# A change to a kernel

A Trainium2 kernel in Tile. Each change is traced through the code before it is run; then its result is given, and at the end why.

## The inputs

From the reference program:

~~~python
D_MODEL = 2048
BATCH = 1
SEQ = 512
DEPTH = 1
N_META = 16
BLOCK = 128
N_PAD = BLOCK - N_META
WINDOW = 128
ATT_HEADS = 16
ATT_KV_HEADS = 4
ATT_GROUP = ATT_HEADS // ATT_KV_HEADS
ATT_HEAD_DIM = D_MODEL // 32
ATT_WIDTH = ATT_HEADS * ATT_HEAD_DIM
ATT_KV_WIDTH = ATT_KV_HEADS * ATT_HEAD_DIM
ML_HEADS = 4
ML_V_DIM = D_MODEL // 8
ML_QK_DIM = ML_V_DIM // 2
ML_WIDTH = ML_HEADS * ML_V_DIM
ML_QK_WIDTH = ML_HEADS * ML_QK_DIM
CONV_WIDTH = 4
GATE_SOFTCAP = 15.0
IN_SIZES = (ATT_WIDTH, ATT_KV_WIDTH, ATT_KV_WIDTH,
            ML_QK_WIDTH, ML_QK_WIDTH, ML_WIDTH,
            ML_WIDTH, ML_HEADS, ML_HEADS)
IN_COLS = sum(IN_SIZES)
MIX_WIDTH = ATT_WIDTH + ML_WIDTH
D_FF = 4 * D_MODEL
N_BUCKETS = 32
MAX_DISTANCE = 128
EPS = 1e-6
NEG = -1e30
kernel_name = "hymba_swa_sink_mlstm_sqrelu"
_drawn_inputs = setup_inputs
def setup_inputs(seed: int = 0) -> dict:
    key = jax.random.key(seed)
    ks = jax.random.split(key, 16)
    f32 = jnp.float32
    nrm = lambda k, shape, s: jax.random.normal(k, shape, f32) * s
    return {
        "x": nrm(ks[0], (BATCH, SEQ, D_MODEL), 1.0),
        "meta_tokens": nrm(ks[1], (N_META, D_MODEL), 1.0),
        "w_in": nrm(ks[2], (DEPTH, D_MODEL, IN_COLS), D_MODEL ** -0.5),
        "conv_w": nrm(ks[3], (DEPTH, CONV_WIDTH, 2 * ML_QK_WIDTH), CONV_WIDTH ** -0.5),
        "conv_b": nrm(ks[4], (DEPTH, 2 * ML_QK_WIDTH), 0.01),
        "b_igate": nrm(ks[5], (DEPTH, ML_HEADS), 0.1),
        "b_fgate": jnp.linspace(3.0, 6.0, ML_HEADS, dtype=f32)[None] + nrm(ks[6], (DEPTH, ML_HEADS), 0.1),
        "attn_sinks": nrm(ks[7], (DEPTH, ATT_HEADS), 0.5),
        "rel_bias": nrm(ks[8], (N_BUCKETS, ATT_HEADS), 0.5),
        "mh_norm": 1.0 + nrm(ks[9], (DEPTH, ML_WIDTH), 0.02),
        "w_out": nrm(ks[10], (DEPTH, MIX_WIDTH, D_MODEL), MIX_WIDTH ** -0.5),
        "norm_mix": 1.0 + nrm(ks[11], (DEPTH, D_MODEL), 0.02),
        "norm_mlp": 1.0 + nrm(ks[12], (DEPTH, D_MODEL), 0.02),
        "w_up": nrm(ks[13], (DEPTH, D_MODEL, D_FF), D_MODEL ** -0.5),
        "w_down": nrm(ks[14], (DEPTH, D_FF, D_MODEL), D_FF ** -0.5),
        "norm_final": 1.0 + nrm(ks[15], (D_MODEL,), 0.02),
    }
def setup_inputs(seed=0):
    import zlib
    import numpy as np
    out = dict(_drawn_inputs(seed))
    spreads = {}
    factors = {'conv_b': 64.0,
     'b_igate': 25.133,
     'attn_sinks': 185.72,
     'mh_norm': 64.652,
     'norm_mix': 4.198,
     'norm_mlp': 10.885,
     'norm_final': 20.753}
    for name, (base, spread) in spreads.items():
        noise = np.random.default_rng([zlib.crc32(name.encode()), seed]).standard_normal(out[name].shape)
        drawn = base * np.exp(spread * noise) if base else spread * noise
        out[name] = __import__('jax').numpy.asarray(drawn.astype(out[name].dtype))
    for name, factor in factors.items():
        out[name] = (out[name] * factor).astype(out[name].dtype)
    return out
~~~

## The kernel

This version passes the check below. Parts that the changes do not touch are left out, as marked.

~~~python
import math
from contextlib import ExitStack
import numpy as np
import concourse.bass as bass
import concourse.tile as tile
from concourse import mybir
from concourse._compat import with_exitstack
F32 = mybir.dt.float32
F32R = mybir.dt.float32r
AF = mybir.ActivationFunctionType
ALU = mybir.AluOpType
PSUM = bass.MemoryType.PSUM
DRAM = bass.MemoryType.DRAM
P = 128
D = 2048
KT = D // P
SEQ = 512
NB = SEQ // P
META = 16
TOK = META + SEQ
HALF = TOK // 2
HEADS = 16
KV = 4
GRP = 4
HD = 64
MH = 4
MV = 256
FF = 8192
NBUCKET = 32
MAXDIST = 128
EPS = 1e-6
NEG = -1e30
NA0 = 4
WARM = 5
QB = 2
NQ = FF // P // 2
HTOK = SEQ // 2
NS_ = 3
MAN = {mybir.EngineType.PE}
ORDER = (0, 1, 3, 4, 6, 5, 2)
VL = 384
VM = 144
Q0, K0, V0, MQ0, MK0, MV0, MO0, G0 = 0, 1024, 1280, 1536, 2048, 2560, 3584, 4608
C_GMIX, C_GMLP, C_MH, C_CW, C_CB, C_SINK, C_GB, C_II = 0, 16, 32, 40, 72, 80, 96, 104
C_ID, C_TRI, C_MASK, C_ONE = 112, 240, 368, 496
C_N = 624
def q_columns():
    cols = []
    for ct in range(8):
        p, g = divmod(ct, GRP)
        for half in range(2):
            h = (2 * p + half) * GRP + g
            cols += list(range(h * HD, (h + 1) * HD))
    return np.array(cols)
def distance_onehot():
    exact = NBUCKET // 2
# ... lines 57 to 70 left out
def hybrid_layer(ctx, tc, io, out):
    nc = tc.nc
    pe, act, dve, pool, sync = nc.tensor, nc.scalar, nc.vector, nc.gpsimd, nc.sync
    cpool = ctx.enter_context(tc.tile_pool(name="cpool", bufs=1))
    wpool = ctx.enter_context(tc.tile_pool(name="wpool", bufs=3))
    xpool = ctx.enter_context(tc.tile_pool(name="xpool", bufs=1))
    gps = ctx.enter_context(tc.tile_pool(name="gps", bufs=4, space=PSUM))
    aps = ctx.enter_context(tc.tile_pool(name="aps", bufs=4, space=PSUM))
    dpool = ctx.enter_context(tc.tile_pool(name="dpool", bufs=1, space=DRAM))
    def bank(shape=(P, 512)):
        return gps.tile(list(shape), F32, tag="g", name="g")
    def abank(shape=(P, 512)):
        return aps.tile(list(shape), F32, tag="a", name="a")
    def xslot(i, shape):
        return xpool.tile(list(shape), F32R, tag=f"s{i}", name=f"s{i}")
    cst = cpool.tile([P, C_N], F32, name="cst")
# ... lines 87 to 94 left out
    mhalf = cpool.tile([P, 8], F32, name="mhalf")
    pool.memset(mhalf[:], -0.5)
    def split(dst_hi, dst_lo, src):
        act.copy(dst_hi, src)
        dve.tensor_tensor(out=dst_lo, in0=src, in1=dst_hi.bitcast(F32), op=ALU.subtract)
    def raw_tile():
        return wpool.tile([P, 2048], F32, tag="raw", name="raw", bufs=2)
    def hi_lo():
        hi = wpool.tile([P, 1024], F32R, tag="whi", name="whi")
        lo = wpool.tile([P, 1024], F32R, tag="wlo", name="wlo")
        return hi, lo
    def units(src):
        raw = raw_tile()
        sync.dma_start(out=raw[:], in_=src)
        for u in range(2):
            hi, lo = hi_lo()
            split(hi[:], lo[:], raw[:, u * 1024 : (u + 1) * 1024])
            yield hi, lo
    def rsqrt_mean(ssq, n, name, width, eps=None):
        v = cpool.tile([P, width], F32, name=name)
        if eps is None:
            pool.tensor_scalar(out=v[:], in0=ssq, scalar1=1.0 / n, scalar2=EPS, op0=ALU.mult, op1=ALU.add)
        else:
            pool.tensor_scalar(out=v[:], in0=ssq, scalar1=1.0 / n, scalar2=None, op0=ALU.mult)
            pool.tensor_tensor(out=v[:], in0=v[:], in1=eps, op=ALU.add)
        pool.tensor_tensor(out=v[:], in0=v[:], in1=mhalf[:, :width], op=ALU.pow)
        return v
    b1 = ExitStack()
    bpool = b1.enter_context(tc.tile_pool(name="bpool", bufs=1))
    qa = [bpool.tile([P, GRP, SEQ], F32, name=f"qa{p}") for p in range(2)]
    mq = bpool.tile([P, MH, SEQ], F32, name="mq")
    mk = bpool.tile([P, MH, TOK], F32, name="mk")
    rbc = bpool.tile([P, TOK], F32, name="rbc")
    xh, xl = [None] * KT, [None] * KT
    wtile = iter(range(64))
    def gemm_wide(bank=bank):
        ps = [bank((P, HALF)) for _ in range(2)]
        for u, (hi, lo) in enumerate(units(io["w1"][next(wtile)])):
# ... lines 133 to 142 left out
    def gemm_real():
        ps = bank()
        for u, (hi, lo) in enumerate(units(io["w1"][next(wtile)])):
            for j in range(8):
                kt = 8 * u + j
                wh, wl = hi[:, j * P : (j + 1) * P], lo[:, j * P : (j + 1) * P]
                xhr, xlr = xh[kt][:, META:], xl[kt][:, META:]
                pe.matmul(ps[:], wh, xhr, start=kt == 0, stop=False)
                pe.matmul(ps[:], wh, xlr, start=False, stop=False)
                pe.matmul(ps[:], wl, xhr, start=False, stop=kt == KT - 1)
        return ps
    groups = [(0, 1), (1, 1)] + [(k, 2) for k in range(2, KT, 2)]
    with tc.tile_pool(name="a0", bufs=1) as a0:
        ps0 = [bank() for _ in range(NA0)]
        warm = a0.tile([P, 256], F32, name="warm", tag="dg")
        dve.memset(warm[:], 0.0)
        act.copy(mhalf[:, :1], mhalf[:, 1:2])
        for _ in range(WARM):
            pe.matmul(ps0[0][:, :256], warm[:, :P], warm[:], start=True, stop=True)
        ssq = cpool.tile([P, NB + 1], F32, name="ssq")
        pool.memset(ssq[:], 1.0)
        def square_sums(b):
            n = P if b < NB else META
            xt = a0.tile([P, D], F32, name="xtok", bufs=2)
            sync.dma_start(out=xt[:n], in_=io["x"][b * P : (b + 1) * P] if b < NB else io["meta"])
            act.activation(xt[:n], xt[:n], AF.Square, accum_out=ssq[:n, b : b + 1])
        for k0, kn in groups:
            xr = a0.tile([P, kn, TOK], F32, name=f"xr{k0}")
# ... lines 171 to 201 left out
        dg = a0.tile([P, NB + 1, P], F32, name="dg", tag="dg")
# ... lines 203 to 211 left out
        rb = a0.tile([P, HEADS], F32, name="rb")
# ... lines 213 to 215 left out
        oh = a0.tile([P, VL + VM], F32, name="oh")
        sync.dma_start(out=oh[:], in_=io["oh"])
        vec = a0.tile([HEADS, VL + VM], F32, name="vec")
# ... lines 219 to 222 left out
        vdram = dpool.tile([HEADS, VL + VM], F32, name="vdram")
        sync.dma_start(out=vdram[:], in_=vec[:])
    def evac_q(ps, ct):
        p, g = divmod(ct, GRP)
        dve.scalar_tensor_tensor(
            out=qa[p][:, g], in0=ps[:], scalar=HD**-0.5, in1=rbc[:, META:], op0=ALU.mult, op1=ALU.mult
        )
    for ct in range(NA0):
        evac_q(ps0[ct], ct)
    def scale_rows(dst, ps):
        for s in range(2):
            sl = slice(s * HALF, (s + 1) * HALF)
            dve.tensor_tensor(out=dst[:, sl], in0=ps[s][:], in1=rbc[:, sl], op=ALU.mult)
    attn = ExitStack()
    apool = attn.enter_context(tc.tile_pool(name="apool", bufs=1, reuse_waits="tile"))
    vtok = apool.tile([P, NB, KV * HD], F32, name="vtok")
    vm = apool.tile([P, GRP, P], F32, name="vm")
    kz = {}
    def k_tile(p, ps):
        ks = apool.tile([P, TOK], F32, name="ks", tag="kv_t", bufs=1)
        scale_rows(ks, ps)
        for half in range(2):
            own, other = slice(half * HD, half * HD + HD), slice((1 - half) * HD, (1 - half) * HD + HD)
            zh, zl = (apool.tile([P, 832], F32R, name=f"kz{half}{i}") for i in range(2))
# ... lines 247 to 257 left out
    def v_tile(p):
        ps = gemm_wide()
        vs = apool.tile([P, TOK], F32, name="vs", tag="kv_t", bufs=1)
        vx = apool.tile([P, GRP, P], F32, name="vx", tag="pt", bufs=4)
# ... lines 262 to 276 left out
    def load_bias(p):
        b0 = apool.tile([P, 2 * GRP, 144], F32, name="b0")
        bb = apool.tile([P, 2 * GRP, 272], F32, name="bb")
        h0 = 2 * p * GRP
        W = VL + VM
        base = vdram[:]
        def win(off, pstep, n):
            return bass.AP(
                tensor=base.tensor, offset=base.offset + h0 * W + off,
                ap=[[pstep, P], [W, 2 * GRP], [1, n]],
            )
# ... lines 288 to 292 left out
    def attend(p, n):
# ... lines 294 to 297 left out
        pm = apool.tile([P, 2, GRP, META], F32, name="pm")
        m0 = 0 if n == 0 else 2 * P
        for half in range(2):
            kv = 2 * p + half
            pr = apool.tile([P, GRP, width], F32, name="pr", tag="pr", bufs=2)
            st = apool.tile([P, 5, GRP], F32, name="st", tag="st", bufs=4)
            mx, mn, es, den, rec = (st[:, i] for i in range(5))
            own, other = slice(half * HD, half * HD + HD), slice((1 - half) * HD, (1 - half) * HD + HD)
            qs = apool.tile([P, GRP, P], F32R, name="qs", tag="qs", bufs=QB)
# ... lines 307 to 339 left out
        for half in range(2):
# ... lines 341 to 343 left out
            own_t = apool.tile([P, GRP, P], F32, name="pt", tag="pt", bufs=4)
# ... lines 345 to 347 left out
            else:
                prev_t = apool.tile([P, GRP, P], F32, name="pt", tag="pt", bufs=4)
# ... lines 350 to 353 left out
                pts.append((own_t, prev_t))
        def keys(i, first, last):
            for half in range(2):
                c = (2 * p + half) * HD
                pe.matmul(
                    o[half * HD : half * HD + HD], vtok[:, n - i, c : c + HD],
                    pts[half][i][:].rearrange("p a b -> p (a b)"), start=first, stop=last,
                )
        def meta_keys(last):
            t = abank((P, P))
            pe.transpose(t[:], pm[:].rearrange("p a b c -> p (a b c)"), ident)
            pt = apool.tile([P, P], F32, name="pt", tag="pt", bufs=4)
            act.copy(pt[:], t[:])
            for g in range(GRP):
                pe.matmul(
                    o[:, g * P : (g + 1) * P], vm[:, g], pt[:], start=False, stop=last and g == GRP - 1
                )
# ... lines 371 to 375 left out
    def conv_tile(c):
        ps = gemm_wide()
        r = bpool.tile([P, TOK + 3], F32, name="cr", tag="cr", bufs=2)
        y = bpool.tile([P, TOK], F32, name="cy", tag="cy", bufs=1)
# ... lines 380 to 401 left out
    NS = NB + 1
    gt = {}
    def gate_tile():
        gr = bpool.tile([P, KT * 8], F32, name="gr")
        gw = bpool.tile([P, KT, 16], F32R, name="gw")
# ... lines 407 to 410 left out
        ps = [bank((P, HALF)) for _ in range(2)]
# ... lines 412 to 418 left out
        g16 = bpool.tile([16, TOK], F32, name="g16", tag="cy", bufs=1)
# ... lines 420 to 427 left out
        G = bpool.tile([P, NS, 8], F32, name="G")
# ... lines 429 to 436 left out
        def small(name):
            return bpool.tile([P, NS, MH], F32, name=name)
        li, lf, t1, t2, z, z2, acc = (small(f"gt{i}") for i in range(7))
# ... lines 440 to 463 left out
        b_, cb, wc, eb = (bpool.tile([P, NS * MH], F32, name=n) for n in ("gb_", "gcb", "gwc", "geb"))
# ... lines 465 to 471 left out
    def open_mlstm(mpool):
        ml["pool"] = mpool
        ml["v"] = mpool.tile([P, NB, MH, MV + 1], F32, name="mv1")
        ml["vm"] = mpool.tile([META, MH, MV + 1], F32, name="mvm")
        ml["C"] = mpool.tile([P, MH, MV + 1], F32, name="C")
        dve.memset(ml["v"][:, :, :, MV:], 1.0)
        dve.memset(ml["vm"][:, :, MV:], 1.0)
    def mv_tile(c):
        h, half = divmod(c, 2)
        ps = gemm_wide()
        vs = ml["pool"].tile([P, TOK], F32, name="mvs", bufs=1)
        scale_rows(vs, ps)
        t = abank((P, NB, P))
        for b in range(NB):
            pe.transpose(t[:, b], vs[:, META + b * P : META + (b + 1) * P], ident)
        act.copy(ml["v"][:, :, h, half * P : (half + 1) * P], t[:])
        t = abank((META, P))
        pe.transpose(t[:], vs[:, :META], ident)
        act.copy(ml["vm"][:, h, half * P : (half + 1) * P], t[:])
    def state_update(s):
# ... lines 492 to 496 left out
        kw = ml["pool"].tile([P, MH, P], F32, name="kw", bufs=1)
        v = ml["vm"] if s == 0 else ml["v"][:, s - 1]
        C = ml["C"]
# ... lines 500 to 512 left out
    def mlstm_block(n):
# ... lines 514 to 517 left out
        db = mp.tile([P, MH, P], F32, name="db", bufs=1)
# ... lines 519 to 525 left out
        e = mp.tile([P, MH, P], F32, name="e", bufs=1)
        qs = mp.tile([P, MH, P], F32, name="qs", bufs=1)
# ... lines 528 to 539 left out
        num = mp.tile([P, MH, MV + 1], F32, name="num", bufs=1)
        st = mp.tile([P, 3, MH], F32, name="mst", bufs=2)
        junk = mp.tile([P, MV], F32, name="mjunk", bufs=1)
# ... lines 543 to 574 left out
    def hm_raw(c):
        h, half = divmod(c, 2)
        return mk[:, h, META:] if half else mq[:, h]
    def mo_evac(c, ps):
        g = ml["pool"].tile([P, SEQ], F32, name=f"mo{c}")
        dve.tensor_tensor(out=g[:], in0=ps[:], in1=rbc[:, META:], op=ALU.mult)
        act.activation(g[:], g[:], AF.Sigmoid)
        return g
# ... lines 583 to 599 left out
    open_mlstm(mls.enter_context(tc.tile_pool(name="mpool", bufs=1, reuse_waits="tile")))
# ... lines 601 to 609 left out
    for kt in range(KT):
        ah[kt], al[kt] = xslot(2 * kt, (P, SEQ)), xslot(2 * kt + 1, (P, SEQ))
        if kt < 8:
            src = qa[kt // GRP][:, kt % GRP]
        else:
            c = kt - 8
            src = gates[c][:]
            dve.scalar_tensor_tensor(
                out=src, in0=hm_raw(c), scalar=mhn[:, c : c + 1], in1=src, op0=ALU.mult, op1=ALU.mult
            )
        split(ah[kt][:], al[kt][:], src)
    mls.close()
    b1.close()
    NJ = 4
    KQ = KT // 2
    hd = [[dpool.tile([P, 512], F32, name=f"hd{j}_{b}") for b in range(NB)] for j in range(NJ)]
    fdram = [dpool.tile([P, 4 * HTOK], F32, name=f"fd{i}") for i in range(NQ)]
    ssh = cpool.tile([P, NB, NJ], F32, name="ssh")
    def square_sum(junk, b, j, src):
        act.activation(junk, src, AF.Square, accum_out=ssh[:, b, j : j + 1])
    def tok_gemm(ps, stat, hi, lo, kts, first, last):
        for j, kt in enumerate(kts):
            wh, wl = hi[:, j * 512 : (j + 1) * 512], lo[:, j * 512 : (j + 1) * 512]
            for b in range(NB):
                a, c = stat(kt, b)
                pe.matmul(ps[b][:], a, wh, start=kt == first, stop=False)
                pe.matmul(ps[b][:], a, wl, start=False, stop=False)
                pe.matmul(ps[b][:], c, wh, start=False, stop=kt == last)
    def mix_stat(kt, b):
        t = slice(b * P, (b + 1) * P)
        return ah[kt][:, t], al[kt][:, t]
    b2s = ExitStack()
    b2 = b2s.enter_context(tc.tile_pool(name="b2", bufs=1, reuse_waits="tile"))
    yh, yl = {}, {}
    for p in ORDER:
        for j in range(2):
            yh[p, j] = b2.tile([P, 2, HTOK], F32R, name=f"yh{p}_{j}")
            yl[p, j] = b2.tile([P, 2, HTOK], F32R, name=f"yl{p}_{j}")
    def sum_tile():
        return b2.tile([P, 1024], F32, name="s", tag="s", bufs=NS_)
    def operand(src):
        w = hi_lo()
        split(w[0][:], w[1][:], src)
        return w
    def w_sum(dst, in0, in1, op):
        dve.tensor_tensor(out=dst[:], in0=in0, in1=in1, op=op)
    def up_quad(quad):
        raws = []
        for i in range(2):
            if quad % 2:
                raw = b2b.tile([P, 2048], F32, name=f"raw{i}")
            else:
                raw = raw_tile()
            sync.dma_start(out=raw[:], in_=io["w3"][quad, i])
            raws.append(raw)
        x11, x12 = raws[0][:, :1024], raws[0][:, 1024:]
        x22, x21 = raws[1][:, :1024], raws[1][:, 1024:]
        s1, s2, s3, s4 = (sum_tile() for _ in range(4))
        nb = abank if quad % 2 else bank
        pa, pb, pc = (nb((P, 2, HTOK)) for _ in range(3))
        pd = nb((P, HTOK))
        def product(p, w, out, q0=0, q1=KQ):
            for q in range(q0, q1):
                wh, wl = (t[:, q * P : (q + 1) * P] for t in w)
                ah_, al_ = yh[p, q // 2][:, q % 2], yl[p, q // 2][:, q % 2]
                pe.matmul(out, wh, ah_, start=q == 0, stop=False)
                pe.matmul(out, wh, al_, start=False, stop=False)
                pe.matmul(out, wl, ah_, start=False, stop=q == KQ - 1)
        pp2, pp6 = pa[:, 1], pd[:]
        if quad == 0:
            pp2, pp6 = pp6, pp2
            w_sum(s1, x21, x22, ALU.add)
            w_sum(s2, s1[:], x11, ALU.subtract)
            w_sum(s4, x12, s2[:], ALU.subtract)
            early = [(p, operand(src), o) for p, src, o in ((0, x11, pa[:, 0]), (1, x12, pp2), (2, s4[:], pc[:, 1]))]
            yield
            product(*early[0], 0, 2)
            yield
            for (p, w, o), q0 in zip(early, (2, 0, 0)):
                product(p, w, o, q0, KQ - 2)
            yield
            for p, w, o in early:
                product(p, w, o, KQ - 2, KQ)
            product(4, operand(s1[:]), pb[:, 1])
            product(3, operand(x22), pc[:, 0])
            w_sum(s3, x11, x21, ALU.subtract)
            product(6, operand(s3[:]), pb[:, 0])
            product(5, operand(s2[:]), pp6)
        else:
            product(0, operand(x11), pa[:, 0])
            product(1, operand(x12), pp2)
            product(3, operand(x22), pc[:, 0])
            w_sum(s1, x21, x22, ALU.add)
            w_sum(s2, s1[:], x11, ALU.subtract)
            product(4, operand(s1[:]), pb[:, 1])
            w_sum(s3, x11, x21, ALU.subtract)
            product(6, operand(s3[:]), pb[:, 0])
            w_sum(s4, x12, s2[:], ALU.subtract)
            product(5, operand(s2[:]), pp6)
            product(2, operand(s4[:]), pc[:, 1])
        d = b2b.tile([P, 4, HTOK], F32, name="d", bufs=2)
        sb = b2b.tile([P, HTOK], F32, name="sb")
        u2 = b2b.tile([P, 1, HTOK], F32, name="u2")
        u = b2b.tile([P, 2, HTOK], F32, name="u")
        act.copy(sb[:], pa[:, 0])
        dve.tensor_tensor(out=d[:, 0], in0=sb[:], in1=pp2, op=ALU.add)
        dve.tensor_tensor(out=u2[:, 0], in0=sb[:], in1=pp6, op=ALU.add)
        dve.tensor_tensor(out=u[:], in0=u2[:].to_broadcast([P, 2, HTOK]), in1=pb[:], op=ALU.add)
        dve.tensor_tensor(out=d[:, 3], in0=u[:, 0], in1=pb[:, 1], op=ALU.add)
        dve.tensor_tensor(out=d[:, 1:3], in0=u[:], in1=pc[:], op=ALU.add)
        flat = d[:].rearrange("p a b -> p (a b)")
        if quad < NQ - 1:
            act.activation(d[:], d[:], AF.Relu)
            act.activation(d[:], d[:], AF.Square)
            act.dma_start(out=fdram[quad][:], in_=flat)
        else:
            dve.scalar_tensor_tensor(out=d[:], in0=d[:], scalar=0.0, in1=d[:], op0=ALU.max, op1=ALU.mult)
            pool.dma_start(out=fdram[quad][:], in_=flat)
    first_quad = up_quad(0)
    with tc.tile_pool(name="b2a", bufs=1, reuse_waits="tile") as b2a:
        for j in range(NJ):
            cols = slice(j * 512, (j + 1) * 512)
            ps = [bank() for _ in range(NB)]
            hs = []
            for r in range(4):
                for u, (hi, lo) in enumerate(units(io["w2"][j, r])):
                    k0 = 4 * r + 2 * u
                    tok_gemm(ps, mix_stat, hi, lo, (k0, k0 + 1), 0, KT - 1)
                hs.append(b2a.tile([P, 512], F32, name=f"hs{r}", bufs=2))
                sync.dma_start(out=hs[r][:], in_=io["x"][r * P : (r + 1) * P, cols])
                if j > 0:
                    pool.tensor_scalar(
                        out=hs[r][:], in0=hs[r][:], scalar1=sc[:, r : r + 1], scalar2=1.0, op0=ALU.mult, op1=ALU.mult
                    )
            y = b2a.tile([P, 4, SEQ], F32, name="y")
            if j == 0:
# ... lines 746 to 753 left out
                epss = cpool.tile([P, NB], F32, name="epss")
# ... lines 755 to 765 left out
            def transposes(i, bs):
                for b in bs:
                    pe.transpose(ts[i][:, b], hs[b][:, i * P : (i + 1) * P], ident)
# ... lines 769 to 790 left out
            t1, t2, t4 = (b2a.tile([P, 2, HTOK], F32, name=f"t{i}")[:] for i in range(3))
# ... lines 792 to 804 left out
    ss2 = cpool.tile([P, NB], F32, name="ss2")
    dve.tensor_reduce(out=ss2[:], in_=ssh[:], op=ALU.add, axis=mybir.AxisListType.X)
    rstd2 = rsqrt_mean(ss2[:], D, "rstd2", NB, epss[:])
    r2 = cpool.tile([P, NB], F32, name="r2")
    pool.tensor_tensor(out=r2[:], in0=rstd2[:], in1=rstd2[:], op=ALU.mult)
    pool.tensor_tensor(out=r2[:], in0=r2[:], in1=sc[:], op=ALU.mult)
    with tc.tile_pool(name="b2b", bufs=1, reuse_waits="tile") as b2b:
        for _ in first_quad:
            pass
        for quad in range(1, NQ):
            for _ in up_quad(quad):
                pass
    b2s.close()
    NC = 8
    FK = FF // P // NC
    FQ = FK // 2
    PLAIN = (0, 1, 7, 3)
    SUMS = (2, 4, 5, 6)
    b3f = ctx.enter_context(tc.tile_pool(name="b3f", bufs=1, reuse_waits="tile"))
    b3r = ctx.enter_context(tc.tile_pool(name="b3r", bufs=1, reuse_waits="tile"))
    b3 = ctx.enter_context(tc.tile_pool(name="b3", bufs=1, reuse_waits="tile"))
    banks = iter(range(1 << 20))
    unit = {}
    xplain, xsums = (14, 15, 0, 1, 2, 3, 4, 5), range(6, 14)
    def gbank(shape=(P, 512)):
        return (bank, abank)[next(banks) // 4 % 2](shape)
    def f_unit(c, pair, f, src):
        shape = (P, 2, HTOK)
        i = 4 * pair + (PLAIN if f in PLAIN else SUMS).index(f)
        if f in PLAIN and c % 2:
            hi, lo = (b3r.tile(list(shape), F32R, name=f"r{i}_{n}") for n in range(2))
        else:
            slot = (xplain if f in PLAIN else xsums)[i]
            hi, lo = (xslot(2 * slot + n, shape) for n in range(2))
        unit[c, pair, f] = hi, lo
        split(hi[:], lo[:], src)
    frs = {}
    def f_load(c, pair):
        if c == pair == 0:
            fr = raw_tile()[:].rearrange("p (u a b) -> p u a b", u=2, a=4)
        else:
            fr = b3f.tile([P, 2, 4, HTOK], F32, name="fr", bufs=2)[:]
        frs[c, pair] = fr
        for u in range(2):
            (sync if c or pair == 0 else pool).dma_start(
                out=fr[:, u].rearrange("p a b -> p (a b)"), in_=fdram[c * FQ + 2 * pair + u][:]
            )
    def f_plain(c, pair):
        for f, i in zip(PLAIN, range(4)):
            f_unit(c, pair, f, frs[c, pair][:, :, i])
    def f_sums(c, pair):
        a11, a12, a21, a22 = (frs[c, pair][:, :, i] for i in range(4))
        s1, s2 = (b3.tile([P, 2, HTOK], F32, name=f"fs{i}")[:] for i in range(2))
        dve.tensor_tensor(out=s1, in0=a21, in1=a22, op=ALU.add)
        dve.tensor_tensor(out=s2, in0=s1, in1=a11, op=ALU.subtract)
        dve.tensor_tensor(out=a12, in0=a12, in1=s2, op=ALU.subtract)
        dve.tensor_tensor(out=a21, in0=a11, in1=a21, op=ALU.subtract)
        for f, src in ((2, a12), (4, s1), (5, s2), (6, a21)):
            f_unit(c, pair, f, src)
    raws_ = iter(range(1, 1 << 20))
    def raw3(src):
        raw = raw_tile() if next(raws_) % 3 < 2 else b3f.tile([P, 2048], F32, name="raw3")
        sync.dma_start(out=raw[:], in_=src)
        return raw
    def add_block(c, j, d):
        for b in range(NB):
            act.activation(d[:, b], d[:, b], AF.Copy, scale=r2[:, b : b + 1])
            pool.dma_start(out=hd[j][b][:], in_=d[:, b], accum_op=ALU.add)
    def f_stat(c, kt, b):
        t = slice(b % 2 * P, b % 2 * P + P)
        q = kt // 2
        hi, lo = unit[c, q // 2, ((0, 1), (7, 3))[b // 2][kt % 2]]
        return hi[:, q % 2, t], lo[:, q % 2, t]
    def down_classic(c, j, done):
        def stat(kt, b):
            return f_stat(c, kt, b)
        ps = [gbank() for _ in range(NB)]
        for r in range(2):
            raw = raw3(io["w4c"][c, j - 2, r])
            for u in range(2):
                hi, lo = operand(raw[:, u * 1024 : (u + 1) * 1024])
                k0 = 4 * r + 2 * u
                tok_gemm(ps, stat, hi, lo, (k0, k0 + 1), 0, FK - 1)
        done(c, j, ps)
    def classic_done(c, j, ps):
        d = b3.tile([P, NB, 512], F32, name="d", bufs=2)
        for b in range(NB):
            act.activation(d[:, b], ps[b][:], AF.Copy, scale=r2[:, b : b + 1])
            pool.dma_start(out=hd[j][b][:], in_=d[:, b], accum_op=ALU.add)
    def down_seven(c, j, done):
        raws = [raw3(io["w4w"][c, j, i]) for i in range(2)]
        y11, y21 = raws[0][:, :1024], raws[0][:, 1024:]
        y22, y12 = raws[1][:, :1024], raws[1][:, 1024:]
        t1, t2, t3, t4 = (b3.tile([P, 1024], F32, name="s", tag="s", bufs=NS_) for _ in range(4))
        ps = {}
        def product(p, w):
            ps[p] = gbank((P, 2, HTOK))
            wh, wl = w
            for t in range(2):
                for q in range(FQ):
                    hi, lo = unit[c, q // 2, p]
                    cols = slice(q * HTOK, (q + 1) * HTOK)
                    a, a2 = (x[:, q % 2, t * P : (t + 1) * P] for x in (hi, lo))
                    pe.matmul(ps[p][:, t], a, wh[:, cols], start=q == 0, stop=False)
                    pe.matmul(ps[p][:, t], a, wl[:, cols], start=False, stop=False)
                    pe.matmul(ps[p][:, t], a2, wh[:, cols], start=False, stop=q == FQ - 1)
        product(0, operand(y11))
        product(1, operand(y21))
        product(2, operand(y22))
        w_sum(t1, y12, y11, ALU.subtract)
        w_sum(t2, y22, t1[:], ALU.subtract)
        product(4, operand(t1[:]))
        w_sum(t3, y22, y12, ALU.subtract)
        product(5, operand(t2[:]))
        w_sum(t4, y21, t2[:], ALU.subtract)
        product(6, operand(t3[:]))
        product(3, operand(t4[:]))
        d = b3.tile([P, NB, 512], F32, name="d", bufs=2)
        sb = b3.tile([P, 2, HTOK], F32, name="sb")
        u0, u1 = (b3.tile([P, 2, HTOK], F32, name=f"u{i}") for i in range(2))
        act.copy(sb[:], ps[0][:])
        def c_out(row, col):
            return d[:, 2 * row : 2 * row + 2, col * HTOK : (col + 1) * HTOK]
        dve.tensor_tensor(out=c_out(0, 0), in0=sb[:], in1=ps[1][:], op=ALU.add)
        dve.tensor_tensor(out=u1[:], in0=sb[:], in1=ps[5][:], op=ALU.add)
        dve.tensor_tensor(out=u0[:], in0=u1[:], in1=ps[6][:], op=ALU.add)
        dve.tensor_tensor(out=u1[:], in0=u1[:], in1=ps[4][:], op=ALU.add)
        dve.tensor_tensor(out=c_out(0, 1), in0=u1[:], in1=ps[2][:], op=ALU.add)
        dve.tensor_tensor(out=c_out(1, 1), in0=u0[:], in1=ps[4][:], op=ALU.add)
        dve.tensor_tensor(out=c_out(1, 0), in0=u0[:], in1=ps[3][:], op=ALU.add)
        done(c, j, d)
    def prepare(c, part):
        for pair in range(2):
            if part == f_plain:
                f_load(c, pair)
            part(c, pair)
    prepare(0, f_plain)
    for c in range(NC - 1):
        if c == 0:
            down_classic(c, 3, classic_done)
            prepare(c, f_sums)
        down_seven(c, 0, add_block)
        down_seven(c, 1, add_block)
        prepare(c + 1, f_plain)
        if c == 0:
            down_classic(c, 2, classic_done)
        else:
            down_seven(c, 2, add_block)
            down_classic(c, 3, classic_done)
        prepare(c + 1, f_sums)
    c = NC - 1
    h1 = [[None] * NJ for _ in range(NB)]
    nf = b3f.tile([P, 2, 4, HTOK], F32, name="fr", bufs=2)[:].rearrange("p a b c -> p (a b c)")
    junk = b3.tile([P, 512], F32, name="junk")
    sync.dma_start(out=nf, in_=io["nf"])
    def load_h1(j):
        for b in range(NB):
            slot = xplain[2 * b + j // 2]
            h1[b][j] = xpool.tile([P, 512], F32, tag=f"s{2 * slot + j % 2}", name=f"h{b}_{j}")
            sync.dma_start(out=h1[b][j][:], in_=hd[j][b][:])
    def add_mlp(src, b, j):
        h = h1[b][j][:]
        dve.scalar_tensor_tensor(out=h, in0=src, scalar=r2[:, b : b + 1], in1=h, op0=ALU.mult, op1=ALU.add)
        square_sum(junk[:], b, j, h)
    def last_done(c, j, blk):
        load_h1(j)
        for b in range(NB):
            add_mlp(blk[b][:] if j == 2 else blk[:, b], b, j)
            dve.tensor_tensor(out=h1[b][j][:], in0=h1[b][j][:], in1=nf[:, j * 512 : (j + 1) * 512], op=ALU.mult)
    down_seven(c, 0, last_done)
    down_seven(c, 1, last_done)
    down_classic(c, 2, last_done)
    load_h1(3)
    wh, wl = [], []
    for r in range(2):
        raw = raw3(io["w4c"][c, 1, r])
        for j in range(4):
            kt = 4 * r + j
            wh.append(xslot(2 * xsums[kt], (P, 512)))
            wl.append(xslot(2 * xsums[kt] + 1, (P, 512)))
            split(wh[kt][:], wl[kt][:], raw[:, j * 512 : (j + 1) * 512])
    for b in range(NB):
        ps = gbank()
        tok = slice(b * P, (b + 1) * P)
        for kt in range(FK):
            a, a2 = f_stat(c, kt, b)
            pe.matmul(ps[:], a, wh[kt][:], start=kt == 0, stop=False)
            pe.matmul(ps[:], a, wl[kt][:], start=False, stop=False)
            pe.matmul(ps[:], a2, wh[kt][:], start=False, stop=kt == FK - 1)
        add_mlp(ps[:], b, 3)
        s1 = b3.tile([P, 1], F32, name=f"s1_{b}")
        dve.tensor_reduce(out=s1[:], in_=ssh[:, b], op=ALU.add, axis=mybir.AxisListType.X)
# ... lines 997 to 1009 left out
def layouts(inputs):
# ... lines 1011 to 1015 left out
    cols = q_columns()
    def kslab(w):
        return w.reshape(KT, P, -1).transpose(1, 0, 2)
# ... lines 1019 to 1024 left out
    tiles += [w_in[:, MO0 + i * P : MO0 + (i + 1) * P] for i in range(8)]
    w1 = np.stack([kslab(t).reshape(P, 2048) for t in tiles])
    wg = kslab(w_in[:, G0 : G0 + 8]).reshape(P, KT * 8)
    w_out = a["w_out"][0]
    w_out = np.concatenate([w_out[cols], w_out[1024:]], axis=0)
    w2 = w_out.reshape(4, 4, P, 4, 512).transpose(3, 0, 2, 1, 4).reshape(4, 4, P, 2048)
    w3 = a["w_up"][0].reshape(4, 2, 2, P, NQ, 2, P)
    w3 = [[w3[:, kh, :, :, :, i].transpose(3, 2, 0, 1, 4).reshape(NQ, P, 1024) for kh in range(2)] for i in range(2)]
    w3 = np.stack(
        [np.concatenate([w3[0][0], w3[0][1]], axis=2), np.concatenate([w3[1][1], w3[1][0]], axis=2)], axis=1
    )
    w4 = a["w_down"][0].reshape(8, 2, 4, P, 4, 512).transpose(0, 4, 1, 3, 2, 5).reshape(8, 4, 2, P, 2048)
    w4c = w4[:, 2:]
    w4q = a["w_down"][0].reshape(8, 4, 2, P, 4, 2, 256)[:, :, :, :, :3]
    w4q = w4q.transpose(0, 4, 2, 5, 3, 1, 6).reshape(8, 3, 2, 2, P, 1024)
    w4w = np.stack(
        [np.concatenate([w4q[:, :, 0, 0], w4q[:, :, 1, 0]], axis=3), np.concatenate([w4q[:, :, 1, 1], w4q[:, :, 0, 1]], axis=3)],
        axis=2,
    )
    cst = np.zeros((P, C_N), f32)
    s = np.arange(P)
    cst[:, C_ID : C_ID + P] = np.eye(P, dtype=f32)
    causal = s[:, None] <= s[None, :]
    cst[:, C_TRI : C_TRI + P] = causal
    cst[:, C_MASK : C_MASK + P] = np.where(causal, f32(0.0), f32(NEG))
    cst[:, C_ONE : C_ONE + P] = 1.0
    cst[:16, C_II : C_II + 8] = np.concatenate([np.eye(8, dtype=f32)] * 2)
    cst[:, C_GMIX : C_GMIX + KT] = a["norm_mix"][0].reshape(KT, P).T
    cst[:, C_GMLP : C_GMLP + KT] = a["norm_mlp"][0].reshape(KT, P).T
    cst[:, C_MH : C_MH + 8] = a["mh_norm"][0].reshape(8, P).T
    cst[:, C_CW : C_CW + 32] = a["conv_w"][0].reshape(4, 8, P).transpose(2, 1, 0).reshape(P, 32)
    cst[:, C_CB : C_CB + 8] = a["conv_b"][0].reshape(8, P).T
    cst[:, C_SINK : C_SINK + HEADS] = a["attn_sinks"][0][None]
    cst[:, C_GB : C_GB + 4] = a["b_igate"][0][None]
    cst[:, C_GB + 4 : C_GB + 8] = a["b_fgate"][0][None]
    nf = np.broadcast_to(a["norm_final"][None], (P, D))
# ... lines 1061 to 1065 left out
def kernel(**inputs):
# ... lines 1067 to 1069 left out
    arrays, io = {}, {}
    for name, v in layouts(inputs).items():
        arrays[f"in_{name}_dram"] = v
        io[name] = nc.dram_tensor(
            f"in_{name}_dram", v.shape, mybir.dt.from_np(v.dtype), kind="ExternalInput"
        ).ap()
    out = nc.dram_tensor("out_0_dram", (SEQ, D), F32, kind="ExternalOutput").ap()
# ... lines 1077 to 1081 left out
~~~

## The check

Each version is built for the chip and then run in the instruction-level simulator with its race detector on. The run must end, and the outputs must be finite and agree with the reference within bounds. A version can fail by a data race, a semaphore race, a deadlock, NaN or inf, wrong values, a read of memory that it has not written, or a refusal by the build. The simulator fills memory that was never written with NaN and refuses most reads of bytes that still belong to an earlier tile. Tile gives a tile its slot at its first write; tiles of one tag take their slots in the order in which the code first writes them, while other ready work may be reordered; a deadlock over slots is found when the kernel is built.

## Change 1, to the kernel above

~~~diff
--- before.py
+++ after.py
@@ -37,7 +37,7 @@
 HTOK = SEQ // 2
 NS_ = 3
 MAN = {mybir.EngineType.PE}
-ORDER = (0, 1, 3, 4, 6, 5, 2)
+ORDER = (0, 1, 5, 4, 6, 2, 3)
 VL = 384
 VM = 144
 Q0, K0, V0, MQ0, MK0, MV0, MO0, G0 = 0, 1024, 1280, 1536, 2048, 2560, 3584, 4608
@@ -623,7 +623,8 @@
     NJ = 4
     KQ = KT // 2
     hd = [[dpool.tile([P, 512], F32, name=f"hd{j}_{b}") for b in range(NB)] for j in range(NJ)]
-    fdram = [dpool.tile([P, 4 * HTOK], F32, name=f"fd{i}") for i in range(NQ)]
+    NC = 8
+    fdram = [[dpool.tile([P, 4, 2, HTOK], F32, name=f"fd{i}_{n}") for n in range(2)] for i in range(NQ // 2)]
     ssh = cpool.tile([P, NB, NJ], F32, name="ssh")
     def square_sum(junk, b, j, src):
         act.activation(junk, src, AF.Square, accum_out=ssh[:, b, j : j + 1])
@@ -666,18 +667,17 @@
         x22, x21 = raws[1][:, :1024], raws[1][:, 1024:]
         s1, s2, s3, s4 = (sum_tile() for _ in range(4))
         nb = abank if quad % 2 else bank
-        pa, pb, pc = (nb((P, 2, HTOK)) for _ in range(3))
-        pd = nb((P, HTOK))
-        def product(p, w, out, q0=0, q1=KQ):
+        def product(p, w, out, q0=0, q1=KQ, start=True):
             for q in range(q0, q1):
                 wh, wl = (t[:, q * P : (q + 1) * P] for t in w)
                 ah_, al_ = yh[p, q // 2][:, q % 2], yl[p, q // 2][:, q % 2]
-                pe.matmul(out, wh, ah_, start=q == 0, stop=False)
-                pe.matmul(out, wh, al_, start=False, stop=False)
-                pe.matmul(out, wl, ah_, start=False, stop=q == KQ - 1)
-        pp2, pp6 = pa[:, 1], pd[:]
+                pe.matmul(out, wh, ah_, start=start and q == 0, stop=False, skip_group_check=True)
+                pe.matmul(out, wh, al_, start=False, stop=False, skip_group_check=True)
+                pe.matmul(out, wl, ah_, start=False, stop=q == KQ - 1, skip_group_check=True)
         if quad == 0:
-            pp2, pp6 = pp6, pp2
+            pa, pb, pc = (nb((P, 2, HTOK)) for _ in range(3))
+            pd = nb((P, HTOK))
+            pp2, pp6 = pd[:], pa[:, 1]
             w_sum(s1, x21, x22, ALU.add)
             w_sum(s2, s1[:], x11, ALU.subtract)
             w_sum(s4, x12, s2[:], ALU.subtract)
@@ -695,36 +695,49 @@
             w_sum(s3, x11, x21, ALU.subtract)
             product(6, operand(s3[:]), pb[:, 0])
             product(5, operand(s2[:]), pp6)
+            d = b2b.tile([P, 4, HTOK], F32, name="d", bufs=2)
+            v = b2b.tile([P, 4, HTOK], F32, name="fs")
+            sb, u2, u = v[:, 2], v[:, 3], v[:, :2]
+            act.copy(sb, pa[:, 0])
+            dve.tensor_tensor(out=d[:, 0], in0=sb, in1=pp2, op=ALU.add)
+            dve.tensor_tensor(out=u2, in0=sb, in1=pp6, op=ALU.add)
+            dve.tensor_tensor(out=u, in0=v[:, 3:].to_broadcast([P, 2, HTOK]), in1=pb[:], op=ALU.add)
+            dve.tensor_tensor(out=d[:, 3], in0=u[:, 0], in1=pb[:, 1], op=ALU.add)
+            dve.tensor_tensor(out=d[:, 1:3], in0=u, in1=pc[:], op=ALU.add)
+            act.activation(d[:], d[:], AF.Relu)
         else:
-            product(0, operand(x11), pa[:, 0])
-            product(1, operand(x12), pp2)
-            product(3, operand(x22), pc[:, 0])
+            X, B = nb((P, HTOK)), nb((P, 2, HTOK))
+            W, Q = B[:, 0], B[:, 1]
+            d = b2b.tile([P, 4, HTOK], F32, name="d", bufs=2)
+            product(0, operand(x11), X[:])
+            act.copy(d[:, 0], X[:])
             w_sum(s1, x21, x22, ALU.add)
             w_sum(s2, s1[:], x11, ALU.subtract)
-            product(4, operand(s1[:]), pb[:, 1])
+            product(1, operand(x12), W)
+            product(5, operand(s2[:]), X[:], start=False)
+            dve.tensor_tensor(out=d[:, 0], in0=d[:, 0], in1=W, op=ALU.add)
+            act.copy(d[:, 2], X[:])
+            product(4, operand(s1[:]), Q)
             w_sum(s3, x11, x21, ALU.subtract)
-            product(6, operand(s3[:]), pb[:, 0])
+            act.copy(d[:, 1], Q)
+            product(6, operand(s3[:]), X[:], start=False)
             w_sum(s4, x12, s2[:], ALU.subtract)
-            product(5, operand(s2[:]), pp6)
-            product(2, operand(s4[:]), pc[:, 1])
-        d = b2b.tile([P, 4, HTOK], F32, name="d", bufs=2)
-        sb = b2b.tile([P, HTOK], F32, name="sb")
-        u2 = b2b.tile([P, 1, HTOK], F32, name="u2")
-        u = b2b.tile([P, 2, HTOK], F32, name="u")
-        act.copy(sb[:], pa[:, 0])
-        dve.tensor_tensor(out=d[:, 0], in0=sb[:], in1=pp2, op=ALU.add)
-        dve.tensor_tensor(out=u2[:, 0], in0=sb[:], in1=pp6, op=ALU.add)
-        dve.tensor_tensor(out=u[:], in0=u2[:].to_broadcast([P, 2, HTOK]), in1=pb[:], op=ALU.add)
-        dve.tensor_tensor(out=d[:, 3], in0=u[:, 0], in1=pb[:, 1], op=ALU.add)
-        dve.tensor_tensor(out=d[:, 1:3], in0=u[:], in1=pc[:], op=ALU.add)
-        flat = d[:].rearrange("p a b -> p (a b)")
-        if quad < NQ - 1:
-            act.activation(d[:], d[:], AF.Relu)
-            act.activation(d[:], d[:], AF.Square)
-            act.dma_start(out=fdram[quad][:], in_=flat)
-        else:
-            dve.scalar_tensor_tensor(out=d[:], in0=d[:], scalar=0.0, in1=d[:], op0=ALU.max, op1=ALU.mult)
-            pool.dma_start(out=fdram[quad][:], in_=flat)
+            act.copy(d[:, 3], X[:])
+            product(2, operand(s4[:]), Q, start=False)
+            dve.tensor_tensor(out=d[:, 3], in0=d[:, 3], in1=d[:, 1], op=ALU.add)
+            act.activation(d[:, 0], d[:, 0], AF.Relu)
+            product(3, operand(x22), X[:], start=False)
+            dve.tensor_tensor(out=d[:, 2], in0=d[:, 2], in1=Q, op=ALU.add)
+            act.activation(d[:, 2:4], d[:, 2:4], AF.Relu)
+            act.activation(d[:, 1], X[:], AF.Relu)
+        act.activation(d[:], d[:], AF.Square)
+        fs = b2b.tile([P, 4, HTOK], F32, name="fs")
+        dve.tensor_tensor(out=fs[:, 0], in0=d[:, 2], in1=d[:, 3], op=ALU.add)
+        dve.tensor_tensor(out=fs[:, 1], in0=fs[:, 0], in1=d[:, 0], op=ALU.subtract)
+        dve.tensor_tensor(out=fs[:, 2], in0=d[:, 2], in1=d[:, 0], op=ALU.subtract)
+        dve.tensor_tensor(out=fs[:, 3], in0=d[:, 1], in1=fs[:, 1], op=ALU.subtract)
+        act.dma_start(out=fdram[quad // 2][0][:, :, quad % 2], in_=d[:])
+        act.dma_start(out=fdram[quad // 2][1][:, :, quad % 2], in_=fs[:])
     first_quad = up_quad(0)
     with tc.tile_pool(name="b2a", bufs=1, reuse_waits="tile") as b2a:
         for j in range(NJ):
@@ -815,9 +828,9 @@
             for _ in up_quad(quad):
                 pass
     b2s.close()
-    NC = 8
     FK = FF // P // NC
     FQ = FK // 2
+    FPOS = (0, 1, 7, 3, 4, 5, 6, 2)
     PLAIN = (0, 1, 7, 3)
     SUMS = (2, 4, 5, 6)
     b3f = ctx.enter_context(tc.tile_pool(name="b3f", bufs=1, reuse_waits="tile"))
@@ -828,42 +841,26 @@
     xplain, xsums = (14, 15, 0, 1, 2, 3, 4, 5), range(6, 14)
     def gbank(shape=(P, 512)):
         return (bank, abank)[next(banks) // 4 % 2](shape)
-    def f_unit(c, pair, f, src):
+    def f_unit(c, pair, f):
         shape = (P, 2, HTOK)
         i = 4 * pair + (PLAIN if f in PLAIN else SUMS).index(f)
-        if f in PLAIN and c % 2:
+        if f in PLAIN and f != 7 and c % 2:
             hi, lo = (b3r.tile(list(shape), F32R, name=f"r{i}_{n}") for n in range(2))
         else:
             slot = (xplain if f in PLAIN else xsums)[i]
             hi, lo = (xslot(2 * slot + n, shape) for n in range(2))
         unit[c, pair, f] = hi, lo
-        split(hi[:], lo[:], src)
-    frs = {}
-    def f_load(c, pair):
-        if c == pair == 0:
-            fr = raw_tile()[:].rearrange("p (u a b) -> p u a b", u=2, a=4)
-        else:
-            fr = b3f.tile([P, 2, 4, HTOK], F32, name="fr", bufs=2)[:]
-        frs[c, pair] = fr
-        for u in range(2):
-            (sync if c or pair == 0 else pool).dma_start(
-                out=fr[:, u].rearrange("p a b -> p (a b)"), in_=fdram[c * FQ + 2 * pair + u][:]
-            )
-    def f_plain(c, pair):
-        for f, i in zip(PLAIN, range(4)):
-            f_unit(c, pair, f, frs[c, pair][:, :, i])
-    def f_sums(c, pair):
-        a11, a12, a21, a22 = (frs[c, pair][:, :, i] for i in range(4))
-        s1, s2 = (b3.tile([P, 2, HTOK], F32, name=f"fs{i}")[:] for i in range(2))
-        dve.tensor_tensor(out=s1, in0=a21, in1=a22, op=ALU.add)
-        dve.tensor_tensor(out=s2, in0=s1, in1=a11, op=ALU.subtract)
-        dve.tensor_tensor(out=a12, in0=a12, in1=s2, op=ALU.subtract)
-        dve.tensor_tensor(out=a21, in0=a11, in1=a21, op=ALU.subtract)
-        for f, src in ((2, a12), (4, s1), (5, s2), (6, a21)):
-            f_unit(c, pair, f, src)
+        pos = FPOS.index(f)
+        fu = b3f.tile([P, 2, HTOK], F32, name="fu", bufs=5)
+        sync.dma_start(out=fu[:], in_=fdram[2 * c + pair][pos // 4][:, pos % 4])
+        split(hi[:], lo[:], fu[:])
+    def prepare(c, fs):
+        for f in fs:
+            for pair in range(2):
+                f_unit(c, pair, f)
     raws_ = iter(range(1, 1 << 20))
     def raw3(src):
-        raw = raw_tile() if next(raws_) % 3 < 2 else b3f.tile([P, 2048], F32, name="raw3")
+        raw = raw_tile() if next(raws_) % 4 < 2 else b3f.tile([P, 2048], F32, name="raw3", bufs=2)
         sync.dma_start(out=raw[:], in_=src)
         return raw
     def add_block(c, j, d):
@@ -880,7 +877,7 @@
             return f_stat(c, kt, b)
         ps = [gbank() for _ in range(NB)]
         for r in range(2):
-            raw = raw3(io["w4c"][c, j - 2, r])
+            raw = raw3(io["w4c"][0, r])
             for u in range(2):
                 hi, lo = operand(raw[:, u * 1024 : (u + 1) * 1024])
                 k0 = 4 * r + 2 * u
@@ -893,68 +890,58 @@
             pool.dma_start(out=hd[j][b][:], in_=d[:, b], accum_op=ALU.add)
     def down_seven(c, j, done):
         raws = [raw3(io["w4w"][c, j, i]) for i in range(2)]
-        y11, y21 = raws[0][:, :1024], raws[0][:, 1024:]
-        y22, y12 = raws[1][:, :1024], raws[1][:, 1024:]
+        y11, y12 = raws[0][:, :1024], raws[0][:, 1024:]
+        y21, y22 = raws[1][:, :1024], raws[1][:, 1024:]
         t1, t2, t3, t4 = (b3.tile([P, 1024], F32, name="s", tag="s", bufs=NS_) for _ in range(4))
-        ps = {}
-        def product(p, w):
-            ps[p] = gbank((P, 2, HTOK))
+        X, W, Q = bank((P, 2, HTOK)), abank((P, 2, HTOK)), abank((P, 2, HTOK))
+        d = b3.tile([P, NB, 512], F32, name="d", bufs=2)
+        def product(p, w, out, start=True):
             wh, wl = w
             for t in range(2):
                 for q in range(FQ):
                     hi, lo = unit[c, q // 2, p]
                     cols = slice(q * HTOK, (q + 1) * HTOK)
                     a, a2 = (x[:, q % 2, t * P : (t + 1) * P] for x in (hi, lo))
-                    pe.matmul(ps[p][:, t], a, wh[:, cols], start=q == 0, stop=False)
-                    pe.matmul(ps[p][:, t], a, wl[:, cols], start=False, stop=False)
-                    pe.matmul(ps[p][:, t], a2, wh[:, cols], start=False, stop=q == FQ - 1)
-        product(0, operand(y11))
-        product(1, operand(y21))
-        product(2, operand(y22))
+                    last = t == 1 and q == FQ - 1
+                    pe.matmul(out[:, t], a, wh[:, cols], start=start and t == q == 0, stop=False, skip_group_check=True)
+                    pe.matmul(out[:, t], a, wl[:, cols], start=False, stop=False, skip_group_check=True)
+                    pe.matmul(out[:, t], a2, wh[:, cols], start=False, stop=last, skip_group_check=True)
+        def c_out(row, col):
+            return d[:, 2 * row : 2 * row + 2, col * HTOK : (col + 1) * HTOK]
+        product(0, operand(y11), X)
+        act.copy(c_out(0, 0), X[:])
         w_sum(t1, y12, y11, ALU.subtract)
         w_sum(t2, y22, t1[:], ALU.subtract)
-        product(4, operand(t1[:]))
-        w_sum(t3, y22, y12, ALU.subtract)
-        product(5, operand(t2[:]))
+        product(1, operand(y21), W)
+        product(5, operand(t2[:]), X, start=False)
+        dve.tensor_tensor(out=c_out(0, 0), in0=c_out(0, 0), in1=W[:], op=ALU.add)
+        act.copy(c_out(0, 1), X[:])
+        w_sum(t3, y12, y22, ALU.subtract)
+        product(4, operand(t1[:]), Q)
+        act.copy(c_out(1, 0), Q[:])
         w_sum(t4, y21, t2[:], ALU.subtract)
-        product(6, operand(t3[:]))
-        product(3, operand(t4[:]))
-        d = b3.tile([P, NB, 512], F32, name="d", bufs=2)
-        sb = b3.tile([P, 2, HTOK], F32, name="sb")
-        u0, u1 = (b3.tile([P, 2, HTOK], F32, name=f"u{i}") for i in range(2))
-        act.copy(sb[:], ps[0][:])
-        def c_out(row, col):
-            return d[:, 2 * row : 2 * row + 2, col * HTOK : (col + 1) * HTOK]
-        dve.tensor_tensor(out=c_out(0, 0), in0=sb[:], in1=ps[1][:], op=ALU.add)
-        dve.tensor_tensor(out=u1[:], in0=sb[:], in1=ps[5][:], op=ALU.add)
-        dve.tensor_tensor(out=u0[:], in0=u1[:], in1=ps[6][:], op=ALU.add)
-        dve.tensor_tensor(out=u1[:], in0=u1[:], in1=ps[4][:], op=ALU.add)
-        dve.tensor_tensor(out=c_out(0, 1), in0=u1[:], in1=ps[2][:], op=ALU.add)
-        dve.tensor_tensor(out=c_out(1, 1), in0=u0[:], in1=ps[4][:], op=ALU.add)
-        dve.tensor_tensor(out=c_out(1, 0), in0=u0[:], in1=ps[3][:], op=ALU.add)
+        product(6, operand(t3[:]), X, start=False)
+        act.copy(c_out(1, 1), X[:])
+        product(2, operand(y22), Q, start=False)
+        dve.tensor_tensor(out=c_out(1, 1), in0=c_out(1, 1), in1=c_out(1, 0), op=ALU.add)
+        product(3, operand(t4[:]), X, start=False)
+        dve.tensor_tensor(out=c_out(0, 1), in0=c_out(0, 1), in1=Q[:], op=ALU.add)
+        act.copy(c_out(1, 0), X[:])
         done(c, j, d)
-    def prepare(c, part):
-        for pair in range(2):
-            if part == f_plain:
-                f_load(c, pair)
-            part(c, pair)
-    prepare(0, f_plain)
+    prepare(0, PLAIN)
+    down_classic(0, 3, classic_done)
+    prepare(0, (5, 4, 6, 2))
     for c in range(NC - 1):
-        if c == 0:
-            down_classic(c, 3, classic_done)
-            prepare(c, f_sums)
-        down_seven(c, 0, add_block)
-        down_seven(c, 1, add_block)
-        prepare(c + 1, f_plain)
-        if c == 0:
-            down_classic(c, 2, classic_done)
-        else:
-            down_seven(c, 2, add_block)
-            down_classic(c, 3, classic_done)
-        prepare(c + 1, f_sums)
+        for j in range(3 if c == 0 else 4):
+            down_seven(c, j, add_block)
+            if j == 1:
+                prepare(c + 1, (0, 1, 3))
+        prepare(c + 1, (5, 4, 6, 2))
+        if c == NC - 2:
+            prepare(c + 1, (7,))
     c = NC - 1
     h1 = [[None] * NJ for _ in range(NB)]
-    nf = b3f.tile([P, 2, 4, HTOK], F32, name="fr", bufs=2)[:].rearrange("p a b c -> p (a b c)")
+    nf = raw_tile()[:]
     junk = b3.tile([P, 512], F32, name="junk")
     sync.dma_start(out=nf, in_=io["nf"])
     def load_h1(j):
@@ -969,15 +956,15 @@
     def last_done(c, j, blk):
         load_h1(j)
         for b in range(NB):
-            add_mlp(blk[b][:] if j == 2 else blk[:, b], b, j)
+            add_mlp(blk[:, b], b, j)
             dve.tensor_tensor(out=h1[b][j][:], in0=h1[b][j][:], in1=nf[:, j * 512 : (j + 1) * 512], op=ALU.mult)
     down_seven(c, 0, last_done)
     down_seven(c, 1, last_done)
-    down_classic(c, 2, last_done)
+    down_seven(c, 2, last_done)
     load_h1(3)
     wh, wl = [], []
     for r in range(2):
-        raw = raw3(io["w4c"][c, 1, r])
+        raw = raw3(io["w4c"][1, r])
         for j in range(4):
             kt = 4 * r + j
             wh.append(xslot(2 * xsums[kt], (P, 512)))
@@ -1034,12 +1021,11 @@
         [np.concatenate([w3[0][0], w3[0][1]], axis=2), np.concatenate([w3[1][1], w3[1][0]], axis=2)], axis=1
     )
     w4 = a["w_down"][0].reshape(8, 2, 4, P, 4, 512).transpose(0, 4, 1, 3, 2, 5).reshape(8, 4, 2, P, 2048)
-    w4c = w4[:, 2:]
-    w4q = a["w_down"][0].reshape(8, 4, 2, P, 4, 2, 256)[:, :, :, :, :3]
-    w4q = w4q.transpose(0, 4, 2, 5, 3, 1, 6).reshape(8, 3, 2, 2, P, 1024)
+    w4c = w4[[0, 7], 3]
+    w4q = a["w_down"][0].reshape(8, 4, 2, P, 4, 2, 256)
+    w4q = w4q.transpose(0, 4, 2, 5, 3, 1, 6).reshape(8, 4, 2, 2, P, 1024)
     w4w = np.stack(
-        [np.concatenate([w4q[:, :, 0, 0], w4q[:, :, 1, 0]], axis=3), np.concatenate([w4q[:, :, 1, 1], w4q[:, :, 0, 1]], axis=3)],
-        axis=2,
+        [np.concatenate([w4q[:, :, i, 0], w4q[:, :, i, 1]], axis=3) for i in range(2)], axis=2
     )
     cst = np.zeros((P, C_N), f32)
     s = np.arange(P)
~~~

### Trace

1. The diff, hunk by hunk.
 - `ORDER` is permuted. It names the `yh`/`yl` tiles of pool b2.
 - `fdram` becomes 16 pairs of DRAM tiles `[P, 4, 2, HTOK]`; `NC` moves up.
 - `product` in `up_quad` gains `start`. Quad 0 keeps pa, pb, pc, pd; the other quads use banks X and B (halves W, Q). `fs` replaces `sb`, `u2`, `u`, and the sums are stored to DRAM.
 - `f_unit` loads from `fdram` through `fu` (bufs=5). Unit 7 now always goes to an `xslot`. `raw3` gets two buffers.
 - `down_classic` reads `w4c[0, r]`. `down_seven` uses X, W, Q and copies partial sums into `d`.
 - The main loop and prepare order change; `nf` moves to `raw_tile()`; the last j=2 becomes `down_seven`.
 - `layouts` rebuilds `w4c` and `w4w`.

2. `ORDER`: its one printed use is the loop creating `yh`/`yl`. (0, 1, 5, 4, 6, 2, 3) still holds each of 0 to 6 once, and each tile has its own name, so no key is missing. Uses in the left-out lines cannot be judged.

3. Up quads 1 to 31. Old results: d0 = p0+p1, d1 = p0+p5+p6+p3, d2 = p0+p5+p4+p2, d3 = p0+p5+p6+p4. New: X = p0 goes to d0, then W = p1 is added. X += p5 goes to d2. Q = p4 goes to d1. X += p6 goes to d3, and `in1=d[:, 1]` adds p4. Q += p2 is added to d2. X += p3 goes through Relu into d1. All four agree, and d1 is overwritten only after d3 has read it.

4. Does the start on Q spoil W, which lies in the same bank? The Trainium skill's PSUM page says a first matmul clears the bits of the whole 2 KiB bank, not the data. W is complete by then, and its one read stands before that start. `product(2, ..., Q, start=False)` finds the bits set by product 4 and adds. X has one start, at product 0. The copies between products are reads that Tile orders within a bank. This closes.

5. Quad 0: pa[:, 0] ends before pp6 = pa[:, 1] starts, and pc[:, 1] before pc[:, 0]. `v` holds u in rows 0 and 1, sb in 2, u2 in 3; every row is written before it is read. The following `fs` of the same tag starts after v's last read. The space is 4 KiB, equal to sb 1 + u2 1 + u 2.

6. Storage: `fdram[quad // 2][0][:, :, quad % 2]` is [P, 4, HTOK], like `d[:]`. Reading `fdram[2 * c + pair][pos // 4][:, pos % 4]` gives [P, 2, HTOK]. Chunk 0 pair 0 reads quads 0 and 1; chunk 7 pair 1 reads entry 15, quads 30 and 31. FPOS sends 0, 1, 7, 3 to rows 0 to 3 of d, and 4, 5, 6, 2 to rows 0 to 3 of fs: s1, s2, a21-a11, a12-s2.

7. Sign question: unit 6 is now a21-a11, where it was a11-a21. `w_sum(t3, y12, y22, ALU.subtract)` is also reversed, so the product is unchanged. In `down_seven`: c00 = p0+p1, c01 = p0+p5+p4+p2, c11 = p0+p5+p6+p4, c10 = p0+p5+p6+p3, as before. The single start at t = q = 0 clears the bank's bits, so t = 1's first matmul overwrites. The values close.

8. Layout: axes of `w4q` are c, j, row half, column half, P, then 1024. The concatenation gives y11|y12 and y21|y22, which match the new unpacking, with four j. `w4[[0, 7], 3]` has shape (2, 2, P, 2048): chunk 0 and chunk 7, both j = 3. The two uses match.

9. Space: b3f goes from 16 + 8 to 10 + 16 KiB; b3r from 32 to 24; b3 loses `fs0`, `fs1`, `sb`, `u0`, `u1`, 10 KiB. The total falls.

10. Slots of xpool, chunk by chunk. Plain units of even c take xplain; odd c use b3r except unit 7. Chunk 0's unit 7 sits at i = 2 and i = 6, which is xplain[2] = 0 (tags s0, s1) and xplain[6] = 4 (tags s8, s9). Chunks 1 to 6 never prepare it. At c = 6, `prepare(c + 1, (7,))` puts chunk 7's unit 7 into s0, s1, s8, s9. The earlier tiles there have finished readers, so this write can start.

11. Who takes those tags next? `load_h1(j)` uses `slot = xplain[2 * b + j // 2]` and tag `s{2 * slot + j % 2}`. For b = 1, j = 0 that is xplain[2] = 0, tag s0; for j = 1, tag s1. For b = 3 they are s8 and s9. Those are exactly unit 7 of chunk 7, hi and lo. In the old kernel chunk 7's unit 7 lay in b3r, since `f in PLAIN and c % 2` held.

12. Is unit 7 dead by then? No. `f_stat` picks `((0, 1), (7, 3))[b // 2][kt % 2]`, so the last j = 3 loop reads unit 7 for b = 2 and 3 at even kt. That loop stands after all three `down_seven(7, ...)` calls, while `load_h1(0)` runs in `last_done` of the first. A tile is released after all its accessors, so `h1_0` takes s0 only after the last loop's b = 2 and 3 matmuls.

13. Can the scheduler run that loop first? Its matmuls need `wh[kt]`, in tags `2 * xsums[kt]`. `wh[0]` takes s12, the hi of unit 2, pair 0, of chunk 7. That unit is read by product(2) in `down_seven(7, 0)`, (7, 1) and (7, 2), so the third call must first reach product(2).

14. In `down_seven(7, 2)`, `product(2, operand(y22), Q, start=False)` adds onto Q after `act.copy(c_out(1, 0), Q[:])` has read it. That copy writes `d`, a tag with `bufs=2`. The two earlier tiles are d of (7, 0) and of (7, 1). Both hold until `add_mlp(blk[:, b], b, j)` has read them, b = 1 included.

15. `add_mlp` for (7, 0), b = 1 reads `h1[1][0]`, which waits for s0. For (7, 1) it reads `h1[1][1]`, which waits for s1. So neither d is freed before the last loop. The cycle is: third d, first two d, h1 in s0/s1, unit 7, last-loop matmuls, wh in s12, product(2) of the third call, third d. Every edge is a data dependence or a slot, so reordering ready work cannot open it.

16. Remaining places: `nf` keeps one of two raw slots to the end of the last j loops; whether the other serves every later `raw_tile()` rests on the free pool, not needed here. `fu` is read and freed by its own split.

17. Forecast: the algebra, banks, layouts and space all hold. The deciding fault is unit 7 of chunk 7 kept in slots that `load_h1` reclaims while the last classic product still needs it. With `d` at two buffers, this closes a slot cycle that the build should find on every schedule.

Verdict before the run: it deadlocks (chance of passing: 4 in 100).

### Result

The version deadlocked.

~~~text
DeadlockException: Deadlock detected!
Tile h1_0_21028 (needed by I-21029, InstDMACopy from kernel.py::951) is waiting for a slot of tag 's0' of pool 'xpool' (bufs=1); all of that tag's slots are held by s0_20791.
Tile h1_1_21268 (needed by I-21269, InstDMACopy from kernel.py::951) is waiting for a slot of tag 's1' of pool 'xpool' (bufs=1); all of that tag's slots are held by s1_20792.
Tile h3_0_21032 (needed by I-21033, InstDMACopy from kernel.py::951) is waiting for a slot of tag 's8' of pool 'xpool' (bufs=1); all of that tag's slots are held by s8_20797.
Tile h3_1_21272 (needed by I-21273, InstDMACopy from kernel.py::951) is waiting for a slot of tag 's9' of pool 'xpool' (bufs=1); all of that tag's slots are held by s9_20798.
Tile s12_21536 (needed by I-21538, InstTensorCopy from kernel.py::98) is waiting for a slot of tag 's12' (without tag= or offset=, a tile's tag is its name) of pool 'xpool' (bufs=1); all of that tag's slots are held by s12_20779.
Tile s16_21544 (needed by I-21546, InstTensorCopy from kernel.py::98) is waiting for a slot of tag 's16' (without tag= or offset=, a tile's tag is its name) of pool 'xpool' (bufs=1); all of that tag's slots are held by s16_20743.
Tile s18_21548 (needed by I-21550, InstTensorCopy from kernel.py::98) is waiting for a slot of tag 's18' (without tag= or offset=, a tile's tag is its name) of pool 'xpool' (bufs=1); all of that tag's slots are held by s18_20767.
Tile d_21297 (needed by I-21326, InstTensorCopy from kernel.py::912) is waiting for a slot of tag 'd' (without tag= or offset=, a tile's tag is its name) of pool 'b3' (bufs=2); all of that tag's slots are held by d_20817, d_21057.
Tile s20_21554 (needed by I-21556, InstTensorCopy from kernel.py::98) is waiting for a slot of tag 's20' (without tag= or offset=, a tile's tag is its name) of pool 'xpool' (bufs=1); all of that tag's slots are held by s20_20785.
[cut]
~~~

## Trying a fix

Steps 10 to 15 found it: `f != 7` puts chunk 7's unit 7 in s0, s1, s8, s9, which h1_0, h1_1, h3_0, h3_1 await, while d_21297 waits for d_20817 and d_21057. Restoring the `b3r` choice separates them; moving `h1` would need four other slots.

~~~diff
--- before.py
+++ after.py
@@ -845,5 +845,5 @@
         shape = (P, 2, HTOK)
         i = 4 * pair + (PLAIN if f in PLAIN else SUMS).index(f)
-        if f in PLAIN and f != 7 and c % 2:
+        if f in PLAIN and c % 2:
             hi, lo = (b3r.tile(list(shape), F32R, name=f"r{i}_{n}") for n in range(2))
         else:
~~~

Unit 7 is prepared only for chunks 0 and 7, so the line moves just chunk 7's four tiles. The `h1` tiles then wait only on finished earlier chunks, and both `d` slots can free. `b3r` returns from 24 to 32 KiB; the three pools still total 8 KiB less than in the passing kernel. `nf` leaves one raw slot, and each later `down_seven` takes one raw and one raw3. A hidden value or race fault remains possible. Chance of passing: 87 in 100.

The patched version passed the check.

The pass confirms that chunk 7's unit 7 in s0, s1, s8 and s9 closed the circle, and that `nf` in a raw slot does not deadlock; the patched version was not run on a chip. The patch cures the fault and adds no ordering. It gives up 8 of the 16 KiB that the change saved in the three pools. Separate tiles for the four `h1` blocks, also 8 KiB, would be another place to mend.

## Why change 1 failed

A slot is freed only after its tile's last reader, so a tile may not hold a slot that another tile must take before that reader can run. The rule comes from the code and the message. Before the change, `if f in PLAIN and c % 2` kept every plain unit of chunk 7 in b3r, so no `h1` tile waited for a unit that the final j = 3 loop still had to read.

On a chip. The build stops while the instructions are being ordered, so no program exists and nothing reaches a chip.

The trace in hindsight. Steps 10 to 15 decided it, and the message and the patched version's pass bear them out. Step 14's edge holds: `product(2, ...)` must wait for the copy of `c_out(1, 0)`, which writes the third `d`; the first write to that `d`, and the one that the message names, is the earlier `act.copy(c_out(0, 0), X[:])`. Step 16's claim that `nf` keeps "one of two raw slots to the end of the last j loops" is not settled by the printed lines: `last_done` reads the columns of `nf` for j = 0 to 2 only, and any read of those for j = 3 lies in the left-out tail. The doubt about `raw_tile()` is settled: the patched version leaves `nf` there and passes.

To carry over. When a tile is moved into a tag that later tiles reuse, find its last reader and check that the reader does not itself depend, directly or through other slots such as a two-buffer `d`, on the tile waiting for that tag.
